# A change to a kernel

A Trainium2 kernel in raw Bass. Each change is traced through the code before it is run; then its result is given, and at the end why.

## The inputs

From the reference program:

~~~python
D_MODEL = 1024
BATCH = 1
SEQ = 512
DEPTH = 2
GRID_W = 64
CTX_LEN = 256
EPS = 1e-6
POOL_WINDOWS = (2, 4, 8, 16)
POOL_GROUPS = len(POOL_WINDOWS)
POOL_GROUP_DIM = D_MODEL // 8
POOL_WIDTH = POOL_GROUPS * POOL_GROUP_DIM
SGU_HEADS = 4
SGU_HEAD_DIM = D_MODEL // 8
SGU_WIDTH = SGU_HEADS * SGU_HEAD_DIM
CHUNK = 128
AB_IN = 2 * POOL_WIDTH + 3 * SGU_WIDTH
AB_MIX = POOL_WIDTH + SGU_WIDTH
FNET_HEADS = 4
FNET_HEAD_DIM = D_MODEL // 8
FNET_WIDTH = FNET_HEADS * FNET_HEAD_DIM
MLA_HEADS = 8
QK_NOPE = 64
QK_ROPE = 32
V_DIM = 64
Q_LORA = D_MODEL // 4
KV_LORA = D_MODEL // 8
MLA_WIDTH = MLA_HEADS * V_DIM
CD_IN = 2 * FNET_WIDTH + Q_LORA + KV_LORA + QK_ROPE + MLA_WIDTH
CD_MIX = FNET_WIDTH + MLA_WIDTH
ROPE_AXIS = QK_ROPE // 2
ROPE_BASE = 10000.0
Q_BLOCK = 128
ALPHA = (2 * DEPTH) ** 0.25
BETA = (8 * DEPTH) ** -0.25
N_EVEN = (DEPTH + 1) // 2
N_ODD = DEPTH // 2
DEPTH_2 = 1
MEM_LEN = 256
NEG_INF = -1e30
CONV_WIDTH = 512
CONV_KERNEL = 31
NSA_HEADS = 8
def setup_inputs(seed=0):
    out = dict(first_inputs(seed))
    for name, value in second_inputs(seed + 1).items():
        if name != "x":
            out[name + "_2"] = value
    return out
def setup_inputs(seed=0):
    import zlib
    import numpy as np
    out = dict(_drawn_inputs(seed))
    spreads = {}
    factors = {'ctx': 8.0,
     'c_ctx': 8.0,
     'ab_b_mod': 8.0,
     'ab_pool_scale': 8.0,
     'ab_sgu_b': 8.0,
     'ab_ln_b': 5.016,
     'cd_b_mod': 8.0,
     'cd_q_norm': 8.0,
     'cd_kv_norm': 8.0,
     'cd_w_q_up': 8.0,
     'cd_w_kv_up': 4.739,
     'cd_ln_b': 4.885,
     'mix_norm_g_2': 6.101,
     'conv_dw_b_2': 3.562,
     'conv_ln_g_2': 6.211,
     'conv_ln_b_2': 7.481,
     'cmp_pos_2': 8.0,
     'cmp_b1_2': 8.0,
     'cmp_b2_2': 8.0,
     'mem_q_norm_g_2': 8.0,
     'mem_kv_norm_g_2': 8.0,
     'peer_norm_g_2': 8.0,
     'peer_w_q_2': 4.14,
     'peer_sub_keys_2': 4.157,
     'peer_u_2': 4.603,
     'peer_v_2': 4.144,
     'final_norm_g_2': 2.823}
    for name, (base, spread) in spreads.items():
        noise = np.random.default_rng([zlib.crc32(name.encode()), seed]).standard_normal(out[name].shape)
        drawn = base * np.exp(spread * noise) if base else spread * noise
        out[name] = __import__('jax').numpy.asarray(drawn.astype(out[name].dtype))
    for name, factor in factors.items():
        out[name] = (out[name] * factor).astype(out[name].dtype)
    return out
~~~

## The kernel

This version passes the check below. Parts that the changes do not touch are left out, as marked.

~~~python
import numpy as np
import concourse.bass as bass
from concourse import mybir
from contextlib import ExitStack
D, L, LC, P = 1024, 512, 256, 128
T = L + LC
KC = D // P
EPS = 1e-6
ALPHA = 4 ** 0.25
NEG = -1e30
SEGS = [(0, L), (L, LC)]
POOL_WINDOWS = (2, 4, 8, 16)
HEADS, QK, DV = 8, 96, 64
N_CMP = 31
# ... lines 15 to 18 left out
N_ROWS = 16 * ITEMS
QUERY_ITEMS = 5
# ... lines 21 to 27 stand in the diff
VEC_SIZES = [("cond", 16), ("ab_b_mod", 24), ("cd_b_mod", 24), ("pool_scale", 4), ("ab_ln_g", 8), ("ab_ln_b", 8),
             ("cd_ln_g", 8), ("cd_ln_b", 8), ("q_norm", 2), ("kv_norm", 1), ("mix_g", 8), ("memq_g", 8),
# ... lines 30 to 48 left out
    def turn(self, n, avoid=()):
        out = []
        for _ in range(n):
            while self.next in avoid:
                self.next = (self.next + 1) % 8
            out.append(self.take(self.next))
            self.next = (self.next + 1) % 8
        return out
    def align(self):
        self.next = 0
def build(nc, a, out):
# ... lines 60 to 64 left out
    AX = mybir.AxisListType.X
    ctx = ExitStack()
    with ctx:
        def sem(name):
            return ctx.enter_context(nc.semaphore(name))
# ... lines 70 to 79 stand in the diff
            v = arena[:, int(kb * KB):int(kb * KB) + n]
            if dt is not None:
                v = v.bitcast(dt)
            if len(shape) == 2:
                v = v.rearrange("p (a b) -> p a b", b=shape[1])
            elif len(shape) == 3:
                v = v.rearrange("p (a b c) -> p a b c", b=shape[1], c=shape[2])
            elif len(shape) == 4:
                v = v.rearrange("p (a b c d) -> p a b c d", b=shape[1], c=shape[2], d=shape[3])
            return v
# ... lines 90 to 93 left out
        def vc(name, i=0, n=1):
            return vec[:, vcol[name] + i:vcol[name] + i + n]
# ... lines 96 to 102 stand in the diff
        H = area(72, KC, T)
        SQ = H
        A_tok = area(96, 6, 512)
        V_tok = area(108, 6, 512)
        GA = area(120, 4, T)
        GB = area(132, 4, T)
        MIX1 = area(120, 8, T)
        U1 = area(144, 4, T)
# ... lines 111 to 116 stand in the diff
        MODR_GATE = area(191, D)
        MODR_CD = area(96, 3 * D)
        KT = area(96, HEADS, T)
# ... lines 120 to 137 left out
        NEWTON = ctx.enter_context(nc.sbuf_tensor("newton", [P, 1024], fp32))
# ... lines 139 to 146 left out
        QR = area(104, 4, L)
# ... lines 148 to 168 left out
        RS2 = area(185, L)
# ... lines 170 to 206 left out
        mod_cd = sm(48).rearrange("p (c s) -> p c s", s=2)
        cond = sm(16).rearrange("p (k s) -> p k s", s=2)
        stats = sm(24 * 6).rearrange("p (n s) -> p n s", s=6)
        mv = sm(48).rearrange("p (n s) -> p n s", s=2)
        sgu_rstd = sm(24)
        sgu_var = sm(24)
# ... lines 213 to 224 left out
        tidf = sm(32)
        best = sm(16)
        nbest = sm(1)
        pos = sm(16).bitcast(u32)
        pa = sm(16).bitcast(u32)
        pb = sm(16).bitcast(u32)
        paf = sm(16)
        pbf = sm(16)
# ... lines 233 to 238 stand in the diff
        eps_col = sm(1)
        bank_full = [sem(f"bank_full{b}") for b in range(8)]
        bank_free = [sem(f"bank_free{b}") for b in range(8)]
        w_full = [sem(f"w_full{s}") for s in range(RING)]
        names = """w_used small_loaded inputs_loaded const_ready dve_step cond_ready mod_ab_ready mod_cd_ready
            h1_dve h1_act x_scaled sgu_stats sgu_var sgu_sqrt vn_ready ug_ready ab_const_loaded residual
            centered squared rstd_ready scaled norm_ready h_ready fft_const_loaded mla_const_loaded
            lora_sq lora_ready k_rope_ready p_max p_ready pt_used nsa_const_loaded pos_loaded angles cos_sin rooted
# ... lines 247 to 253 stand in the diff
            return psum[p0:p1, j[0] * 512 + lo:j[0] * 512 + lo + n]
        def claim(pe, j):
# ... lines 256 to 259 left out
        def full(eng, j):
            eng.wait_ge(bank_full[j[0]], j[1])
        def freed(ins, j):
            ins.then_inc(bank_free[j[0]], 1)
        def read_out(eng, jobs):
            last = {}
            for b, n in jobs:
                last[b] = max(n, last.get(b, 0))
            for b, n in last.items():
                eng.wait_ge(bank_free[b], n)
        J = Jobs()
        j_mod_ab_rows = J.turn(4)
        j_mod_ab = J.turn(1)
        j_ab_tok = J.turn(12)
# ... lines 274 to 287 stand in the diff
        j_kr = J.turn(2)
        j_fin = J.turn(4)
# ... lines 290 to 314 left out
        j_cd_out = J.turn(8, [mean_cd[0][0]])
        j_pos = J.turn(1)
        j_ln_cd = [mean_cd, J.turn(1)]
        j_pos += J.turn(1)
        j_rms_mix = J.turn(1)
# ... lines 320 to 329 left out
        j_vct = J.turn(1)
# ... lines 331 to 390 left out
        def _(sp):
            sp.dma_start(vec[:, :], a["vec"]).then_inc(S["small_loaded"], 16)
            sp.dma_start(rows[:, :], a["rows"]).then_inc(S["small_loaded"], 16)
            sp.dma_start(ident[:, :], a["ident"]).then_inc(S["small_loaded"], 16)
            def load(b, slot):
                sp.dma_start(wring[:, slot, :, :, :].rearrange("p a k m -> p (a k m)"), a["weights"][b, :, :])\
                  .then_inc(w_full[slot], 16)
# ... lines 398 to 412 left out
            for t in range(4):
                sp.wait_ge(S["fin_ready"], t + 1)
                sp.dma_start(out[t * P:(t + 1) * P, :], HTT[:, t, :]).then_inc(S["out_stored"], 16)
            sp.wait_ge(S["out_stored"], 64)
        @block.tensor
        def _(pe):
# ... lines 419 to 424 left out
            def feat(j, w, src, lo, n, m=P, ready=None):
                claim(pe, j)
                kc = KC
                for k in range(kc):
                    if ready is not None:
                        pe.wait_ge(S["h_ready"], ready + k + 1)
                    ins = mm(bank(j, n, p1=m), w[:, k, 0:m], src[:, k, lo:lo + n], start=(k == 0), stop=(k == kc - 1))
                done(ins, j)
            def modulation_rows(name, jobs, blocks=range(6)):
                for b in blocks:
                    w = weights(name, b)
                    claim(pe, jobs[b])
                    for k in range(KC):
                        for half in range(2):
                            ins = mm(bank(jobs[b], 256, 256 * half, 64 * half, 64 * half + 2), cond[:, k, :],
                                     w[:, 2 * half:2 * half + 2, k, :], start=(k == 0), stop=(k == KC - 1))
                    done(ins, jobs[b])
                    release_block(jobs[b])
# ... lines 443 to 448 left out
            def release_block(job):
                pe.wait_ge(bank_full[job[0]], job[1])
                pe.sem_inc(S["w_used"], 1)
# ... lines 452 to 469 left out
            def norm_sum(job, src, lo, n, kc, ready, r0):
                claim(pe, job)
                for k in range(kc):
                    pe.wait_ge(ready, r0 + k + 1)
                    ins = mm(bank(job, n), ones[:, :], src[:, k, lo:lo + n], start=(k == 0), stop=(k == kc - 1))
                done(ins, job)
# ... lines 476 to 480 left out
            for half in range(2):
                w = weights("ab_in", half)
                for t in range(6):
# ... lines 484 to 487 left out
                    for k in range(KC):
                        if (half, t) == (0, 0):
                            pe.wait_ge(S["h1_dve"], k + 1)
                        ins = mm(bank(j), H[:, k, t * P:(t + 1) * P], w[:, :, k, :], start=(k == 0), stop=(k == KC - 1))
                    done(ins, j)
                release_block(j)
            for b in range(3):
                w = weights("ab_in", 2 + b)
                for c in range(4):
# ... lines 497 to 503 stand in the diff
                    j = j_pool[2 * g + s]
                    claim(pe, j)
                    for t in range(tiles):
                        src = [q for q in (t - 1, t, t + 1) if 0 <= q < tiles]
                        for q in src:
                            m = 3 if q == t - 1 else 4 if q == t + 1 else (0 if t == 0 else 2 if t == tiles - 1 else 1)
                            ins = mm(bank(j, P, t * P), A_tok[:, first + q, g * P:(g + 1) * P], POOLM[:, g, m, :],
# ... lines 511 to 516 stand in the diff
                    read_out(pe, [j_pool[2 * g + s]])
                    claim(pe, j)
                    done(mm(bank(j, n), POOLW[:, g, :], D1[:, g, lo:lo + n], start=True, stop=True), j)
            modulation_columns(j_gate_rows, j_gate[0], MODR_GATE, 8)
            pe.wait_ge(S["vn_ready"], 24)
            for h in range(4):
                for s, (tiles, first) in enumerate(((4, 0), (2, 4))):
# ... lines 524 to 551 stand in the diff
                w = weights("cd_in", b)
                for c in range(4):
                    feat(jobs[c], w[:, c, :, :], H, 0, L)
# ... lines 555 to 557 left out
            mm(bank(j_lora[0]), ones[:, :], CQSQ[0][:, :], start=True, stop=False)
            done(mm(bank(j_lora[0]), ones[:, :], CQSQ[1][:, :], start=False, stop=True), j_lora[0])
# ... lines 560 to 628 left out
            def values1(i):
# ... lines 630 to 641 left out
                if qt == 3:
                    done(ins, jo)
                    pe.wait_ge(bank_full[jo[0]], jo[1])
                    pe.sem_inc(S["pt_used"], 1)
# ... lines 646 to 693 left out
            for kv in range(2):
                j = j_hid[kv]
                claim(pe, j)
                for lp in range(16):
                    src = KC2[:, kv, :, 2 * lp:2 * lp + 16 * (N_CMP - 1) + 1:16]
                    ins = mm(bank(j, 2 * N_CMP), CMPW1[:, kv, lp, :], src, start=(lp == 0), stop=(lp == 15))
# ... lines 700 to 702 left out
            for g in range(2):
                ins = mm(bank(j_kct[0], N_CMP, p0=64 * g, p1=64 * g + 64), CMPW2[:, 0, :], HD[:, 0, N_CMP * g:N_CMP * (g + 1)],
                         start=True, stop=True)
# ... lines 706 to 712 stand in the diff
            read_out(pe, j_v2 + j_kct + j_vct + j_qr2 + j_kr2)
            def cmp_scores(hh):
# ... lines 715 to 754 left out
            def values2(i):
# ... lines 756 to 762 left out
                if i % 16 == 15:
                    done(ins, jo)
                    pe.wait_ge(bank_full[jo[0]], jo[1])
                    pe.sem_inc(S["pt_used"], 1)
# ... lines 767 to 827 left out
            def mq_sum(c):
                pe.wait_ge(S["squared"], 36 + c + 1)
# ... lines 830 to 833 left out
            pe.wait_ge(S["h_ready"], 32)
# ... lines 835 to 854 left out
            def values3(i):
# ... lines 856 to 867 left out
                if qt == 3:
                    pe.wait_ge(bank_full[jo[0]], jo[1])
                    pe.sem_inc(S["pt_used"], 1)
# ... lines 871 to 882 left out
            def pe_sum(c):
                pe.wait_ge(S["squared"], 44 + c + 1)
# ... lines 885 to 894 left out
            def query_steps(h, first, last):
                w = weights("peer_q", h // 2)
                for n in range(first, last):
# ... lines 898 to 901 left out
                    if (h, p) == (0, 0):
                        pe.wait_ge(S["h_ready"], 32 + k + 1)
# ... lines 904 to 920 left out
            def weighted_rows(b):
                for i in BATCHES[b]:
# ... lines 923 to 933 left out
                    if r == 127:
                        pe.wait_ge(bank_full[j_y[t][1][0]], j_y[t][1][1])
                        pe.sem_inc(S["row_used"], 1)
                    else:
                        ins.then_inc(S["row_used"], 1)
# ... lines 939 to 957 left out
        def _(act):
            fn = nc.scalar.activation
# ... lines 960 to 964 left out
            def modulation_rows_out(job, b, dst):
                for half in range(2):
                    col = b * 512 + 256 * half
                    copy_out(job, dst[0:2, col:col + 256], 256, p0=64 * half, p1=64 * half + 2, free=(half == 1), lo=256 * half)
            act.wait_ge(S["small_loaded"], 48)
            fn(cond[:, :, :].rearrange("p k s -> p (k s)"), vc("cond", 0, 16), ACT.Silu).then_inc(S["cond_ready"], 1)
# ... lines 971 to 980 left out
            for k in range(KC):
                fn(X[:, k, :], X[:, k, :], ACT.Copy, scale=ALPHA).then_inc(S["x_scaled"], 1)
            for t in range(6):
                copy_out(j_ab_tok[t], A_tok[:, t, :])
            for t in range(6):
                copy_out(j_ab_tok[6 + t], V_tok[:, t, :])
# ... lines 987 to 997 stand in the diff
                for k in range(kc):
                    if ready is not None:
                        act.wait_ge(ready, r0 + k + 1)
# ... lines 1001 to 1027 stand in the diff
                fn(CQSQ[c][:, :], CQ[:, c, :], ACT.Square).then_inc(S["lora_sq"], 1)
            fn(LSQ[:, :], CKV[:, :], ACT.Square).then_inc(S["lora_sq"], 1)
            for c in range(4):
                copy_out(j_fin[c], F_IN[:, c, :])
            for jobs, dst in ((j_fg, FG), (j_dg, DG)):
                for c in range(4):
                    copy_out(jobs[c], dst[:, c, :], func=ACT.Silu)
            root(j_lora[0], RSQ[:, :], L)
# ... lines 1036 to 1056 left out
            def pt_out(i0, i, j, dst, n, ring=2):
                if i >= ring:
                    act.wait_ge(S["pt_used"], i0 + i - ring + 1)
                copy_out(j, dst, n)
# ... lines 1061 to 1063 left out
            for i in range(N1 + 1):
                if i < N1:
                    after(i, j_pt1)
# ... lines 1067 to 1082 stand in the diff
                copy_out(j_cb[c], SB2[:, c, :], func=ACT.Sigmoid)
            for c in range(4):
                copy_out(j_q2[c], QN[:, c, :])
            for kv in range(2):
                j = j_k2[kv]
                for g in range(2):
                    copy_out(j, KC2[0:64, kv, g, :], p0=64 * g, p1=64 * g + 64, free=False)
                    copy_out(j, KC2[64:128, kv, g, 0:L - 1], n=L - 1, lo=1, p0=64 * g, p1=64 * g + 64, free=(g == 1))
# ... lines 1091 to 1095 left out
            for kv in range(2):
                read_out(act, [j_pos[kv]])
                full(act, j_hid[kv])
                freed(fn(HD[:, kv, 0:2 * N_CMP], bank(j_hid[kv], 2 * N_CMP), ACT.Gelu_apprx_tanh,
                         bias=cmp_bias[:, kv:kv + 1]), j_hid[kv])
# ... lines 1101 to 1104 left out
            def cmp_exp(hh):
                act.wait_ge(S["cmp_shifted"], hh + 1)
                fn(PC[:, :, 0:N_CMP], PC[:, :, 0:N_CMP], ACT.Exp, scale=0.125).then_inc(S["cmp_exp"], 1)
# ... lines 1108 to 1111 left out
            def exp2(i):
# ... lines 1113 to 1116 left out
                fn(P2[:, i % 4, 0:n], SM[:, i % 4, 0:n], ACT.Exp, bias=nmx[:, i % 8:i % 8 + 1], scale=0.125,
                   accum_out=rsum[:, i % 8:i % 8 + 1]).then_inc(S["p_exp"], 1)
# ... lines 1119 to 1125 left out
            for i in range(65):
# ... lines 1127 to 1134 left out
                if i == 1:
                    act.wait_ge(S["mem_loaded"], 16)
                    for k in range(KC):
                        fn(MEMSQ[:, k, :], MEMT[:, k, :], ACT.Square).then_inc(S["mem_sq"], 1)
# ... lines 1139 to 1150 left out
                if i == 49:
                    for c in range(4):
                        act.wait_ge(S["scaled"], 24 + c + 1)
                        fn(CACC[:, c, :], CACC[:, c, :], ACT.Silu, bias=vc("conv_ln_b", c), scale=vc("conv_ln_g", c))\
                            .then_inc(S["mix_conv"], 1)
            for k in range(KC):
                read_out(act, [j_out2[k]])
                fn(SQ[:, k, 0:L], X[:, k, 0:L], ACT.Square).then_inc(S["squared"], 1)
# ... lines 1159 to 1178 left out
            for k in range(KC):
                read_out(act, [j_mo[k]])
                fn(SQ[:, k, 0:L], X[:, k, 0:L], ACT.Square).then_inc(S["squared"], 1)
# ... lines 1182 to 1196 left out
            def topk_exp(n):
                act.wait_ge(S["topk_max"], n + 1)
                fn(gexp[:, :], best[:, :], ACT.Exp, bias=nbest[:, :], accum_out=gsum[:, :]).then_inc(S["topk_exp"], 1)
            def activate(b):
# ... lines 1201 to 1203 left out
                fn(x, x, ACT.Gelu_apprx_tanh).then_inc(S["gelu_done"], 1)
            def diagonals(b):
                act.wait_ge(S["wgt_ready"], b + 1)
                for i in BATCHES[b]:
                    if i >= 4:
                        act.wait_ge(S["row_used"], i - 3)
                    n, e = divmod(i, 16)
                    fn(DIAG[i % 4], ident[:, :], ACT.Copy, scale=GATES[:, n, e:e + 1]).then_inc(S["diag_ready"], 1)
            def square(t):
                act.wait_ge(S["y_free"], t + 1)
                fn(JUNK[:, :], HTT[:, t, :], ACT.Square, accum_out=fsq[:, t:t + 1]).then_inc(S["fin_sq"], 1)
# ... lines 1215 to 1250 left out
        def _(dve):
            steps = [0]
            v = nc.vector
            def link(ins):
                steps[0] += 1
                ins.then_inc(S["dve_step"], 1)
                dve.wait_ge(S["dve_step"], steps[0])
# ... lines 1258 to 1262 left out
            v.memset(ones[:, :], 1.0).then_inc(S["const_ready"], 1)
            def modulation_sums(job, bias, dst, first, n):
                full(dve, job)
                ins = v.tensor_tensor(dst[:, first:first + n, :], bank(job, 2 * n).rearrange("p (c s) -> p c s", s=2),
                                      vc(bias, first, n).rearrange("p (c o) -> p c o", o=1).to_broadcast([P, n, 2]), ALU.add)
                freed(ins, job)
                read_out(dve, [job])
            def modulation(job, bias, dst, ready, n=24):
                modulation_sums(job, bias, dst, 0, n)
                v.tensor_scalar(dst[:, 8:16, :], dst[:, 8:16, :], 1.0, None, ALU.add).then_inc(ready, 1)
            dve.wait_ge(S["small_loaded"], 48)
            modulation(j_mod_ab[0], "ab_b_mod", mod_ab, S["mod_ab_ready"], 16)
            dve.wait_ge(S["mod_ab_ready"], 1)
            dve.wait_ge(S["inputs_loaded"], 16)
            for k in range(KC):
                v.tensor_scalar(H[:, k, 0:L], X[:, k, 0:L], mod_ab[:, 8 + k, 0:1], mod_ab[:, k, 0:1], ALU.mult, ALU.add)\
                    .then_inc(S["h1_dve"], 1)
            read_out(dve, j_ab_tok[6:])
# ... lines 1281 to 1291 stand in the diff
            dve.wait_ge(S["sgu_sqrt"], 1)
            link(v.reciprocal(sgu_rstd[:, :], sgu_rstd[:, :]))
            link(v.tensor_scalar(sgu_var[:, :], mv[:, :, 1], EPS, None, ALU.add))
            link(newton(sgu_rstd[:, :], sgu_var[:, :], sgu_tmp[:, :]))
            for t in range(6):
                for h in range(4):
                    i = 4 * t + h
# ... lines 1299 to 1304 stand in the diff
                j = j_pool[i]
                full(dve, j)
                freed(v.tensor_copy(D1[:, g, lo:lo + n], bank(j, n)), j)
            read_out(dve, j_ab_feat[0:8])
            for i in range(8):
                g, s = divmod(i, 2)
                lo, n = SEGS[s]
                j = j_poolw[i]
                full(dve, j)
                freed(v.scalar_tensor_tensor(out=GA[:, g, lo:lo + n], in0=bank(j, n), scalar=vc("pool_scale", g),
# ... lines 1315 to 1326 stand in the diff
                    j = j_ab_out[2 * c + s]
                    full(dve, j)
                    freed(v.scalar_tensor_tensor(out=X[:, c, lo:lo + n], in0=bank(j, n), scalar=mod_ab[:, 16 + c, s:s + 1],
                                                 in1=X[:, c, lo:lo + n], op0=ALU.mult, op1=ALU.add), j)
            counts = {"centered": 0, "rooted": 0, "rstd": 0, "scaled": 0, "h": 0}
            def center(j, buf, lo, n, kc, size):
                full(dve, j)
                for k in range(kc):
                    ins = v.scalar_tensor_tensor(out=buf[:, k, lo:lo + n], in0=bank(j, n), scalar=-1.0 / size,
                                                 in1=buf[:, k, lo:lo + n], op0=ALU.mult, op1=ALU.add)
                    ins.then_inc(S["centered"], 1)
                counts["centered"] += kc
                dve.wait_ge(S["centered"], counts["centered"])
                freed(v.tensor_copy(spare_col[:, :], bank(j, 1)), j)
            def variance(j, size, n):
                full(dve, j)
                freed(v.tensor_scalar(NEWTON[:, 0:n], bank(j, n), 1.0 / size, EPS, ALU.mult, ALU.add), j)
                read_out(dve, [j])
# ... lines 1345 to 1351 stand in the diff
            def invert(j, rs, size, n=L):
                variance(j, size, n)
                inverse(rs, n)
            def scale(rs, buf, lo, n, kc):
                for k in range(kc):
                    v.tensor_tensor(buf[:, k, lo:lo + n], buf[:, k, lo:lo + n], rs, ALU.mult).then_inc(S["scaled"], 1)
                counts["scaled"] += kc
            def rms_apply(rs, gain, src, dst, n, kc=KC):
                for k in range(kc):
                    v.scalar_tensor_tensor(out=dst[:, k, 0:n], in0=src[:, k, 0:n], scalar=vc(gain, k), in1=rs,
                                           op0=ALU.mult, op1=ALU.mult).then_inc(S["h_ready"], 1)
                counts["h"] += kc
# ... lines 1364 to 1382 stand in the diff
            for c in range(2):
                v.scalar_tensor_tensor(out=CQ[:, c, :], in0=CQ[:, c, :], scalar=vc("q_norm", c), in1=RSQ[:, :],
                                       op0=ALU.mult, op1=ALU.mult).then_inc(S["lora_ready"], 1)
            for lo, n in SEGS:
                v.scalar_tensor_tensor(out=CKV[:, lo:lo + n], in0=CKV[:, lo:lo + n], scalar=vc("kv_norm"),
# ... lines 1388 to 1407 left out
            def row_max(i, j, n, scale):
# ... lines 1409 to 1411 left out
                v.tensor_scalar(nmx[:, c:c + 1], mx[:, c:c + 1], -scale, None, ALU.mult).then_inc(S["p_max"], 1)
            def normalise(i, j, buf, gate=None):
# ... lines 1414 to 1417 left out
                if gate is None:
                    v.tensor_scalar(buf, buf, rinv[:, c:c + 1], None, ALU.mult).then_inc(S["p_ready"], 1)
                else:
                    v.tensor_scalar(buf, buf, rinv[:, c:c + 1], gate, ALU.mult, ALU.mult).then_inc(S["p_ready"], 1)
            row_max(0, j_s1[0], T, QK ** -0.5)
            row_max(1, j_s1[1], T, QK ** -0.5)
            for i in range(N1):
                normalise(i, j_s1[i], PB[:, i % 2, :])
                if i + 2 < N1:
                    row_max(i + 2, j_s1[i + 2], T, QK ** -0.5)
                if i % 8 == 3 and i > 3:
                    j = j_o1[i // 8 - 1]
                    full(dve, j)
                    freed(v.tensor_tensor(DG[:, i // 8 - 1, :], bank(j), DG[:, i // 8 - 1, :], ALU.mult), j)
# ... lines 1432 to 1447 stand in the diff
            c2 = float(np.float32(TWO_PI - c1))
            c3 = float(np.float32(TWO_PI - c1 - c2))
            PI = float(np.nextafter(np.float32(np.pi), np.float32(0)))
            dve.wait_ge(S["pos_loaded"], 16)
            link(v.tensor_copy(ANG[:, :], POSI[:, :]))
            link(v.tensor_scalar(ANG[:, :], ANG[:, :], vc("inv_freq"), None, ALU.mult))
            link(v.tensor_scalar(ANK[:, :], ANG[:, :], 1.0 / TWO_PI, MAGIC, ALU.mult, ALU.add))
            link(v.tensor_scalar(ANK[:, :], ANK[:, :], MAGIC, None, ALU.subtract))
            for c in (c1, c2, c3):
                link(v.scalar_tensor_tensor(out=ANG[:, :], in0=ANK[:, :], scalar=-c, in1=ANG[:, :], op0=ALU.mult, op1=ALU.add))
            v.tensor_scalar(ANG[:, :], ANG[:, :], PI, -PI, ALU.min, ALU.max).then_inc(S["angles"], 1)
            dve.wait_ge(S["angles"], 1)
            link(v.tensor_scalar(ANK[:, :], ANG[:, :], np.pi / 2, None, ALU.is_gt))
# ... lines 1461 to 1467 stand in the diff
                j = j_pos[kv]
                full(dve, j)
                freed(v.tensor_tensor(cmp_bias[:, kv:kv + 1], bank(j, 1), vc("cmp_b1", kv), ALU.add), j)
# ... lines 1471 to 1494 left out
            for n_, j in enumerate(j_qr2 + j_kr2):
                raw = QN[:, n_, :] if n_ < 4 else (KS, KW)[n_ - 4][:, :]
                dst = QR[:, n_, :] if n_ < 4 else raw
# ... lines 1498 to 1503 left out
            def cmp_shift(hh):
# ... lines 1505 to 1513 left out
                v.tensor_tensor(pc, pc, cmx[:, :].rearrange("p (t o) -> p t o", o=1).to_broadcast([P, 4, N_CMP]),
                                ALU.subtract).then_inc(S["cmp_shifted"], 1)
# ... lines 1516 to 1536 left out
            dve.wait_ge(S["mask_loaded"], 16)
# ... lines 1538 to 1540 left out
            for i in range(64):
# ... lines 1542 to 1544 left out
                dve.wait_ge(S["p_exp"], i + 1)
# ... lines 1546 to 1645 left out
            def dots(b):
                for i in BATCHES[b]:
                    dve.wait_ge(row_full[ROW_PLACE[i]], 16 * ROW_USE[i])
                    u = ROW[ROW_PLACE[i]][:, 0:D]
                    v.tensor_tensor_reduce(out=u, in0=u, in1=HNT[:, i // 128, :], scale=1.0, scalar=0.0,
                                           op0=ALU.mult, op1=ALU.add, accum_out=DOTS[:, i:i + 1]).then_inc(S["u_dotted"], 1)
# ... lines 1652 to 1657 left out
            def add_y(t):
# ... lines 1659 to 1663 left out
                dve.sem_inc(S["y_free"], 1)
# ... lines 1665 to 1700 left out
        def _(pool):
            g = nc.gpsimd
            def load(dst, name, ready):
                pool.dma_start(dst, a[name]).then_inc(S[ready], 16)
            def flat2(x):
                return x.rearrange("p a b -> p (a b)")
# ... lines 1707 to 1709 left out
            load(flat2(X[:, :, :]), "xin", "inputs_loaded")
            pool.wait_ge(S["h1_dve"], KC)
# ... lines 1712 to 1725 stand in the diff
            load(flat2(FNETW[:, :, :]), "fnet_w", "fft_const_loaded")
            read_out(pool, j_krr + j_kr)
# ... lines 1728 to 1731 left out
            load(POSI[:, :], "positions", "pos_loaded")
# ... lines 1733 to 1750 left out
            for i in range(N_ROWS):
# ... lines 1752 to 1754 left out
                if ROW_BEFORE[i] is not None:
                    pool.wait_ge(S["row_used"], ROW_BEFORE[i] + 1)
# ... lines 1757 to 1777 left out
        lo, hi = np.clip(t - w // 2, 0, L), np.clip(t + w - w // 2, 0, L)
# ... lines 1779 to 1810 left out
def kernel(**inputs):
# ... lines 1812 to 1820 left out
    q2 = np.concatenate([w2[:, 1024 + 64 * h:1088 + 64 * h] for h in heads], axis=1)
    kv2 = [w2[:, 1536 + P * n:1664 + P * n] for n in range(6)]
    mats = [
# ... lines 1824 to 1831 stand in the diff
                        pad(np.concatenate([kv2[3], kv2[5], w2[:, 2304:2328]], axis=1), 512)], axis=1),
        i["w_mem_k_2"][0], i["w_mem_v_2"][0][:, 0:512],
        np.concatenate([out2[0:512]] + [out2[512 + 64 * h:576 + 64 * h] for h in heads], axis=0),
        i["w_mem_v_2"][0][:, 512:D], i["w_mem_q_2"][0], i["w_mem_o_2"][0], i["peer_w_q_2"][0],
    ]
    kvup = i["cd_w_kv_up"][0].reshape(P, HEADS, 2, 64)
    x, cx = i["x"][0], i["ctx"][0]
# ... lines 1839 to 1841 left out
    vecs = {
# ... lines 1843 to 1849 left out
        "conv_w": i["conv_dw_w_2"][0].reshape(TAPS, 4, P).transpose(2, 1, 0).reshape(P, 4 * TAPS),
        "conv_b": columns(i["conv_dw_b_2"][0]), "conv_ln_g": columns(i["conv_ln_g_2"][0]),
        "conv_ln_b": columns(i["conv_ln_b_2"][0]), "cmp_b1": i["cmp_b1_2"][0].T,
        "cmp_b2": np.concatenate([i["cmp_b2_2"][0, 0], i["cmp_b2_2"][0, 0]])[:, None],
        "inv_freq": c.pop("inv_freq"), "cmp_valid": c.pop("cmp_valid"), "iota16": c.pop("iota16"),
    }
# ... lines 1856 to 1862 stand in the diff
        "sgu_w": i["ab_sgu_w"][0].transpose(2, 0, 1).reshape(P, -1),
        "w_q_up": rows_of(i["cd_w_q_up"][0], 2),
        "w_kv_up": kvup.transpose(0, 2, 1, 3).reshape(P, D),
        "fnet_w": rows_of(i["cd_fnet_w"][0], 4),
        "cmp_w1": i["cmp_w1_2"][0].reshape(2, 16, P, P).transpose(2, 0, 1, 3).reshape(P, -1),
        "cmp_w2": i["cmp_w2_2"][0].transpose(1, 0, 2).reshape(P, -1),
        "cmp_pos": i["cmp_pos_2"][0].reshape(2, 16, P).transpose(2, 0, 1).reshape(P, -1),
# ... lines 1870 to 1885 left out
~~~

## The check

Each version is built for the chip and then run in the instruction-level simulator with its race detector on. The run must end, and the outputs must be finite and agree with the reference within bounds. A version can fail by a data race, a semaphore race, a deadlock, NaN or inf, wrong values, a read of memory that it has not written, or a refusal by the build. The simulator fills memory that was never written with NaN and refuses most reads of bytes that still belong to an earlier tile.

## Change 1, to the kernel above

~~~diff
--- before.py
+++ after.py
@@ -21,7 +21,7 @@
 BATCHES = [range(i, i + 2) for i in range(0, 16 * QUERY_ITEMS, 2)] + [range(i, i + 4) for i in range(16 * QUERY_ITEMS, N_ROWS, 4)]
 ITEM_BATCHES = [[b for b, rows_ in enumerate(BATCHES) if rows_[0] // 16 == n] for n in range(ITEMS)]
 ROW_KB = [48, 56, 64, 176, 184, 0, 8, 16, 24, 32, 40, 128, 136]
-BLOCKS = [("ab_mod", 4), ("ab_in", 5), ("ab_gate", 2), ("ab_out", 2), ("cd_mod", 6), ("cd_in", 4), ("cd_out", 2), ("in2", 5),
+BLOCKS = [("ab_mod", 4), ("ab_in", 5), ("ab_gate", 2), ("cd_mod_lo", 3), ("ab_out", 2), ("cd_mod_hi", 3), ("cd_in", 4), ("cd_out", 2), ("in2", 5),
           ("mem_k", 2), ("mem_v_lo", 1), ("out2", 2), ("mem_v_hi", 1), ("mem_q", 2), ("mem_o", 2), ("peer_q", 4)]
 N_BLOCKS = sum(n for _, n in BLOCKS)
 BLOCK_SLOT = [b % RING if b < N_BLOCKS - 2 else (b - 2) % RING for b in range(N_BLOCKS)]
@@ -70,10 +70,10 @@
         KB = 256
         arena = ctx.enter_context(nc.sbuf_tensor("arena", [P, 195 * KB + 64], fp32))
         vec = ctx.enter_context(nc.sbuf_tensor("vec", [P, N_VEC], fp32))
-        rows = ctx.enter_context(nc.sbuf_tensor("rows", [1, 576], fp32))
+        rows = ctx.enter_context(nc.sbuf_tensor("rows", [1, 64], fp32))
         ident = ctx.enter_context(nc.sbuf_tensor("ident", [P, P], fp32))
         ones = ctx.enter_context(nc.sbuf_tensor("ones", [P, P], fp32))
-        small = ctx.enter_context(nc.sbuf_tensor("small", [P, 928], fp32))
+        small = ctx.enter_context(nc.sbuf_tensor("small", [P, 976], fp32))
         psum = ctx.enter_context(nc.psum_tensor("psum", [P, 8 * 512], fp32))
         def area(kb, *shape, dt=None):
             n = int(np.prod(shape))
@@ -96,7 +96,7 @@
         scol = [0]
         def sm(n):
             scol[0] += n
-            assert scol[0] <= 928
+            assert scol[0] <= 976
             return small[:, scol[0] - n:scol[0]]
         wring = area(0, RING, 4, KC, P)
         X = area(48, KC, T)
@@ -111,6 +111,7 @@
         POOLM = area(156, 4, 5, P)
         POOLW = area(166, 4, P)
         SGUW = area(168, 4, P)
+        SGUB = area(173, 4, P)
         RS1 = area(170, T)
         D1 = area(72, 4, T)
         MODR_AB = area(144, 2 * D)
@@ -233,6 +234,10 @@
         exf = sm(32)
         gexp = sm(16)
         gsum = sm(1)
+        fold_g = sm(16).rearrange("p (k s) -> p k s", s=2)
+        fold_b = sm(16).rearrange("p (k s) -> p k s", s=2)
+        alpha_g = sm(8)
+        alpha_b = sm(8)
         fsq = sm(4)
         frt = sm(4)
         ftmp = sm(4)
@@ -247,7 +252,7 @@
             uc_ready conv_pad conv_tap conv_y cmp_exp cmp_ready cmp_pt_used mix_conv
             mem_loaded mem_sq mem_ready subk_loaded fin_loaded idx_ready select_step topk_max topk_exp u_dotted
             gelu_done wgt_ready diag_ready y_full y_free fin_sq fin_sqrt fin_ready
-            out_stored row_used p_exp cmp_shifted mask_loaded""".split()
+            out_stored sgu_biased ug_biased row_used p_exp cmp_shifted mask_loaded""".split()
         S = {n: sem(n) for n in names}
         row_full = [sem(f"row_full{i}") for i in range(len(ROW_KB))]
         def bank(j, n=512, lo=0, p0=0, p1=P):
@@ -274,14 +279,15 @@
         j_ab_feat = J.turn(24)
         j_pool = J.turn(8)
         j_gate_rows = J.turn(2)
+        j_mod_cd_rows = J.turn(3)
         j_poolw = J.turn(8)
         j_gate = J.turn(1)
         j_sgu = J.turn(8)
         mean_ab = J.turn(2)
         j_ab_out = J.turn(16, [j[0] for j in mean_ab])
-        j_mod_cd_rows = J.turn(4, [j[0] for j in mean_ab])
+        j_mod_cd_rows += J.turn(2, [j[0] for j in mean_ab])
         j_ln_ab = [mean_ab, J.turn(2)]
-        j_mod_cd_rows += J.turn(2)
+        j_mod_cd_rows += J.turn(1)
         j_mod_cd = J.turn(1)
         j_cq = J.turn(2)
         j_ckv = J.turn(2)
@@ -497,7 +503,7 @@
                     for s, (lo, n) in enumerate(SEGS):
                         feat(j_ab_feat[8 * b + 2 * c + s], w[:, c, :, :], H, lo, n)
                 release_block(j_ab_feat[8 * b + 7])
-            pe.wait_ge(S["ab_const_loaded"], 48)
+            pe.wait_ge(S["ab_const_loaded"], 64)
             read_out(pe, j_ab_tok)
             for g in range(4):
                 for s, (tiles, first) in enumerate(((4, 0), (2, 4))):
@@ -511,6 +517,7 @@
                                      start=(q == src[0]), stop=(q == src[-1]))
                     done(ins, j)
             modulation_rows("ab_gate", j_gate_rows, range(2))
+            modulation_rows("cd_mod_lo", j_mod_cd_rows[0:3], range(3))
             for g in range(4):
                 for s, (lo, n) in enumerate(SEGS):
                     j = j_poolw[2 * g + s]
@@ -524,28 +531,27 @@
                     j = j_sgu[2 * h + s]
                     claim(pe, j)
                     for t in range(tiles):
-                        mm(bank(j, P, t * P), ones[0:1, :], rows[0:1, h * P:(h + 1) * P], start=True, stop=False)
                         ins = mm(bank(j, P, t * P), V_tok[:, first + t, h * P:(h + 1) * P], SGUW[:, h, :],
-                                 start=False, stop=True)
+                                 start=True, stop=True)
                     done(ins, j)
-            read_out(pe, j_poolw + j_sgu)
+            read_out(pe, j_poolw)
+            pe.wait_ge(S["sgu_biased"], 8)
             def ab_mean(c):
                 for s, (lo, n) in enumerate(SEGS):
                     read_out(pe, [j_ab_out[2 * c + s]])
                     sum_step(j_ln_ab[0][s], X, lo, n, c)
             output("ab_out", j_ab_out, MIX1, SEGS, ab_mean)
-            modulation_rows("cd_mod", j_mod_cd_rows, range(0, 4))
-            for s, (lo, n) in enumerate(SEGS):
-                norm_sum(j_ln_ab[1][s], SQ, lo, n, KC, S["squared"], KC * s)
-            modulation_rows("cd_mod", j_mod_cd_rows, range(4, 6))
+            modulation_rows("cd_mod_hi", j_mod_cd_rows[3:6], range(0, 3))
+            norm_sum(j_ln_ab[1][0], SQ, 0, L, KC, S["squared"], 0)
             modulation_columns(j_mod_cd_rows, j_mod_cd[0], MODR_CD)
+            norm_sum(j_ln_ab[1][1], SQ, L, LC, KC, S["squared"], KC)
             w = weights("cd_in", 0)
             for c in range(2):
                 feat(j_cq[c], w[:, c, :, :], H, 0, L, ready=0 if c == 0 else None)
-            pe.wait_ge(S["h_ready"], 16)
             for s, (lo, n) in enumerate(SEGS):
+                if s == 1:
+                    pe.wait_ge(S["h_ready"], 16)
                 feat(j_ckv[s], w[:, 2, :, :], H, lo, n)
-            for s, (lo, n) in enumerate(SEGS):
                 feat(j_kr[s], w[:, 3, :, :], H, lo, n, m=32)
             release_block(j_kr[1])
             for b, jobs in ((1, j_fin), (2, j_fg), (3, j_dg)):
@@ -706,7 +712,7 @@
             done(ins, j_kct[0])
             claim(pe, j_vct[0])
             for g in range(2):
-                mm(bank(j_vct[0], 64, 64 * g, p1=N_CMP), ones[0:1, 0:N_CMP], rows[0:1, 512:576], start=True, stop=False)
+                mm(bank(j_vct[0], 64, 64 * g, p1=N_CMP), ones[0:1, 0:N_CMP], rows[0:1, 0:64], start=True, stop=False)
                 ins = mm(bank(j_vct[0], 64, 64 * g, p1=N_CMP), HD[:, 1, N_CMP * g:N_CMP * (g + 1)], CMPW2[:, 1, :],
                          start=False, stop=True)
             done(ins, j_vct[0])
@@ -987,11 +993,11 @@
             for c in range(4):
                 for s, (lo, n) in enumerate(SEGS):
                     copy_out(j_ab_feat[2 * c + s], GA[:, c, lo:lo + n], n, ACT.Silu)
+            act.wait_ge(S["sgu_var"], 24)
+            fn(sgu_rstd[:, :], mv[:, :, 1], ACT.Sqrt, bias=eps_col[:, :]).then_inc(S["sgu_sqrt"], 1)
             for c in range(4):
                 for s, (lo, n) in enumerate(SEGS):
                     copy_out(j_ab_feat[16 + 2 * c + s], GB[:, c, lo:lo + n], n, ACT.Silu)
-            act.wait_ge(S["sgu_var"], 24)
-            fn(sgu_rstd[:, :], mv[:, :, 1], ACT.Sqrt, bias=eps_col[:, :]).then_inc(S["sgu_sqrt"], 1)
             for b in range(2):
                 modulation_rows_out(j_gate_rows[b], b, MODR_GATE)
             def squares(dst, src, lo, n, kc, ready=None, r0=0):
@@ -1001,27 +1007,29 @@
                     fn(dst[:, k, lo:lo + n], src[:, k, lo:lo + n], ACT.Square).then_inc(S["squared"], 1)
             def root(j, dst, n):
                 read_out(act, [j])
-                fn(dst, NEWTON[:, 0:n], ACT.Sqrt).then_inc(S["rooted"], 1)
-            def gain_bias(lo, n, g, b, kc, buf, r0):
-                for k in range(kc):
-                    act.wait_ge(S["scaled"], r0 + k + 1)
-                    fn(buf[:, k, lo:lo + n], buf[:, k, lo:lo + n], ACT.Identity, bias=vc(b, k), scale=vc(g, k))\
-                        .then_inc(S["norm_ready"], 1)
+                fn(dst, NEWTON[:, 0:n], ACT.Abs_reciprocal_sqrt).then_inc(S["rooted"], 1)
+            for b in range(3):
+                modulation_rows_out(j_mod_cd_rows[b], b, MODR_CD)
             for s, (lo, n) in enumerate(SEGS):
                 squares(SQ, X, lo, n, KC, S["centered"], KC * s)
-            for b in range(4):
+            for b in range(3, 5):
                 modulation_rows_out(j_mod_cd_rows[b], b, MODR_CD)
-            for s, (lo, n) in enumerate(SEGS):
-                root(j_ln_ab[1][s], RS1[:, lo:lo + n], n)
-            for b in range(4, 6):
+            for b in range(5, 6):
                 modulation_rows_out(j_mod_cd_rows[b], b, MODR_CD)
-            for s, (lo, n) in enumerate(SEGS):
-                gain_bias(lo, n, "ab_ln_g", "ab_ln_b", KC, X, KC * s)
+            root(j_ln_ab[1][0], RS1[:, 0:L], L)
+            act.wait_ge(S["mod_cd_ready"], 1)
+            def modulated(s, lo, n):
+                for k in range(KC):
+                    act.wait_ge(S["scaled"], KC * s + k + 1)
+                    fn(H[:, k, lo:lo + n], X[:, k, lo:lo + n], ACT.Identity, bias=fold_b[:, k, s:s + 1],
+                       scale=fold_g[:, k, s:s + 1]).then_inc(S["h_ready"], 1)
+            modulated(0, 0, L)
+            root(j_ln_ab[1][1], RS1[:, L:T], LC)
+            modulated(1, L, LC)
             for c in range(2):
                 copy_out(j_cq[c], CQ[:, c, :])
             for s, (lo, n) in enumerate(SEGS):
                 copy_out(j_ckv[s], CKV[:, lo:lo + n], n)
-            for s, (lo, n) in enumerate(SEGS):
                 copy_out(j_kr[s], KR[0:32, lo:lo + n], n, p1=32)
             read_out(act, j_cq + j_ckv)
             for c in range(2):
@@ -1067,16 +1075,17 @@
                     soft_exp(i, PB[:, i % 2, :], T, QK ** -0.5, j_s1[i])
                 if i >= 1:
                     pt_out(0, i - 1, j_pt1[i - 1], PTB[(i - 1) % 4][:, :], T, ring=4)
-            squares(SQ, X, 0, L, KC, S["centered"], 16)
-            root(j_ln_cd[1][0], RS2[:, :], L)
-            gain_bias(0, L, "cd_ln_g", "cd_ln_b", KC, X, 16)
-            act.wait_ge(S["norm_ready"], 24)
-            squares(SQ, X, 0, L, KC)
-            root(j_rms_mix[0], RS2[:, :], L)
             act.wait_ge(S["angles"], 1)
             fn(SIN[:, :], ANG[:, :], ACT.Sin).then_inc(S["cos_sin"], 1)
             act.wait_ge(S["angles"], 2)
             fn(COS[:, :], ANK[:, :], ACT.Sin).then_inc(S["cos_sin"], 1)
+            squares(SQ, X, 0, L, KC, S["centered"], 16)
+            root(j_ln_cd[1][0], RS2[:, :], L)
+            for k in range(KC):
+                act.wait_ge(S["scaled"], 16 + k + 1)
+                fn(SQ[:, k, 0:L], X[:, k, 0:L], ACT.Square, bias=vc("cd_ln_b", k), scale=vc("cd_ln_g", k))\
+                    .then_inc(S["squared"], 1)
+            root(j_rms_mix[0], RS2[:, :], L)
             for c in range(4):
                 copy_out(j_ca[c], CA[:, c, :])
             for c in range(4):
@@ -1281,11 +1290,6 @@
             for t in range(6):
                 for h in range(4):
                     v.bn_stats(stats[:, 4 * t + h, :], V_tok[:, t, h * P:(h + 1) * P]).then_inc(S["sgu_stats"], 1)
-            for c in range(4):
-                for s, (lo, n) in enumerate(SEGS):
-                    j = j_ab_feat[8 + 2 * c + s]
-                    full(dve, j)
-                    freed(v.tensor_copy(U1[:, c, lo:lo + n], bank(j, n)), j)
             dve.wait_ge(S["sgu_stats"], 24)
             for i in range(24):
                 v.bn_aggr(mv[:, i, :], stats[:, i, :]).then_inc(S["sgu_var"], 1)
@@ -1299,6 +1303,11 @@
                     vs = V_tok[:, t, h * P:(h + 1) * P]
                     v.tensor_scalar(vs, vs, mv[:, i, 0:1], sgu_rstd[:, i:i + 1], ALU.subtract, ALU.mult)\
                         .then_inc(S["vn_ready"], 1)
+            for c in range(4):
+                for s, (lo, n) in enumerate(SEGS):
+                    j = j_ab_feat[8 + 2 * c + s]
+                    full(dve, j)
+                    freed(v.tensor_copy(U1[:, c, lo:lo + n], bank(j, n)), j)
             for i in range(8):
                 g, s = divmod(i, 2)
                 lo, n = SEGS[s]
@@ -1315,12 +1324,22 @@
                                              in1=GA[:, g, lo:lo + n], op0=ALU.mult, op1=ALU.mult), j)
             modulation_sums(j_gate[0], "ab_b_mod", mod_ab, 16, 8)
             dve.wait_ge(S["ug_ready"], 4)
+            def gate_bias(i):
+                h, s = divmod(i, 2)
+                lo, n = SEGS[s]
+                dve.wait_ge(S["ug_biased"], h + 1)
+                read_out(dve, [j_sgu[i]])
+                v.tensor_tensor(GB[:, h, lo:lo + n], GB[:, h, lo:lo + n], U1[:, h, lo:lo + n], ALU.add)\
+                    .then_inc(S["sgu_biased"], 1)
             for i in range(8):
                 h, s = divmod(i, 2)
                 lo, n = SEGS[s]
                 j = j_sgu[i]
                 full(dve, j)
                 freed(v.tensor_tensor(GB[:, h, lo:lo + n], bank(j, n), GB[:, h, lo:lo + n], ALU.mult), j)
+                if i:
+                    gate_bias(i - 1)
+            gate_bias(7)
             dve.wait_ge(S["x_scaled"], KC)
             for c in range(8):
                 for s, (lo, n) in enumerate(SEGS):
@@ -1345,7 +1364,6 @@
             def inverse(rs, n):
                 counts["rooted"] += 1
                 dve.wait_ge(S["rooted"], counts["rooted"])
-                link(v.reciprocal(rs, rs))
                 newton(rs, NEWTON[:, 0:n], NEWTON[:, 512:512 + n]).then_inc(S["rstd_ready"], 1)
                 counts["rstd"] += 1
                 dve.wait_ge(S["rstd_ready"], counts["rstd"])
@@ -1364,19 +1382,26 @@
             read_out(dve, j_ab_out)
             for s, (lo, n) in enumerate(SEGS):
                 center(j_ln_ab[0][s], X, lo, n, KC, D)
-            for s, (lo, n) in enumerate(SEGS):
-                invert(j_ln_ab[1][s], RS1[:, lo:lo + n], D, n)
-                scale(RS1[:, lo:lo + n], X, lo, n, KC)
-            modulation(j_mod_cd[0], "cd_b_mod", mod_cd, S["mod_cd_ready"])
-            dve.wait_ge(S["mod_cd_ready"], 1)
-            for s, (lo, n) in enumerate(SEGS):
-                for k in range(KC):
-                    dve.wait_ge(S["norm_ready"], KC * s + k + 1)
-                    v.tensor_scalar(H[:, k, lo:lo + n], X[:, k, lo:lo + n], mod_cd[:, 8 + k, s:s + 1],
-                                    mod_cd[:, k, s:s + 1], ALU.mult, ALU.add).then_inc(S["h_ready"], 1)
-            dve.wait_ge(S["h_ready"], 16)
+            variance(j_ln_ab[1][0], D, L)
+            modulation_sums(j_mod_cd[0], "cd_b_mod", mod_cd, 0, 24)
+            link(v.tensor_scalar(mod_cd[:, 8:16, :], mod_cd[:, 8:16, :], 1.0, None, ALU.add))
+            def per_chunk(name):
+                return vc(name, 0, KC).rearrange("p (k o) -> p k o", o=1).to_broadcast([P, KC, 2])
+            link(v.tensor_tensor(fold_b[:, :, :], mod_cd[:, 8:16, :], per_chunk("ab_ln_b"), ALU.mult))
+            v.tensor_tensor(fold_g[:, :, :], mod_cd[:, 8:16, :], per_chunk("ab_ln_g"), ALU.mult)
+            link(v.tensor_tensor(fold_b[:, :, :], fold_b[:, :, :], mod_cd[:, 0:8, :], ALU.add))
+            v.tensor_scalar(alpha_g[:, :], vc("ab_ln_g", 0, KC), ALPHA, None, ALU.mult)
+            link(v.tensor_scalar(alpha_b[:, :], vc("ab_ln_b", 0, KC), ALPHA, None, ALU.mult))
+            dve.sem_inc(S["mod_cd_ready"], 1)
+            inverse(RS1[:, 0:L], L)
+            scale(RS1[:, 0:L], X, 0, L, KC)
+            variance(j_ln_ab[1][1], D, LC)
+            inverse(RS1[:, L:T], LC)
+            scale(RS1[:, L:T], X, L, LC, KC)
             for k in range(KC):
-                v.tensor_scalar(X[:, k, 0:L], X[:, k, 0:L], ALPHA, None, ALU.mult).then_inc(S["residual"], 1)
+                dve.wait_ge(S["h_ready"], k + 1)
+                v.tensor_scalar(X[:, k, 0:L], X[:, k, 0:L], alpha_g[:, k:k + 1], alpha_b[:, k:k + 1], ALU.mult, ALU.add)\
+                    .then_inc(S["residual"], 1)
             invert(j_lora[0], RSQ[:, :], 256)
             invert(j_lora[1], RSKV[:, 0:L], P)
             invert(j_lora[2], RSKV[:, L:T], P, LC)
@@ -1432,16 +1457,6 @@
             j = j_o1[3]
             full(dve, j)
             freed(v.tensor_tensor(DG[:, 3, :], bank(j), DG[:, 3, :], ALU.mult), j)
-            dve.wait_ge(S["residual"], KC)
-            for c in range(8):
-                j = j_cd_out[c]
-                full(dve, j)
-                freed(v.scalar_tensor_tensor(out=X[:, c, 0:L], in0=bank(j), scalar=mod_cd[:, 16 + c, 0:1],
-                                             in1=X[:, c, 0:L], op0=ALU.mult, op1=ALU.add), j)
-            read_out(dve, j_cd_out)
-            center(j_ln_cd[0][0], X, 0, L, KC, D)
-            invert(j_ln_cd[1][0], RS2[:, :], D)
-            scale(RS2[:, :], X, 0, L, KC)
             MAGIC = 1.5 * 2.0 ** 23
             TWO_PI = 2 * np.pi
             c1 = 6.28125
@@ -1461,7 +1476,21 @@
             link(v.scalar_tensor_tensor(out=ANK[:, :], in0=ANK[:, :], scalar=-TWO_PI, in1=ANG[:, :], op0=ALU.mult, op1=ALU.add))
             link(v.tensor_scalar(ANK[:, :], ANK[:, :], np.pi / 2, None, ALU.add))
             v.tensor_scalar(ANK[:, :], ANK[:, :], PI, -PI, ALU.min, ALU.max).then_inc(S["angles"], 1)
-            dve.wait_ge(S["norm_ready"], 24)
+            dve.wait_ge(S["residual"], KC)
+            for c in range(8):
+                j = j_cd_out[c]
+                full(dve, j)
+                freed(v.scalar_tensor_tensor(out=X[:, c, 0:L], in0=bank(j), scalar=mod_cd[:, 16 + c, 0:1],
+                                             in1=X[:, c, 0:L], op0=ALU.mult, op1=ALU.add), j)
+            read_out(dve, j_cd_out)
+            center(j_ln_cd[0][0], X, 0, L, KC, D)
+            invert(j_ln_cd[1][0], RS2[:, :], D)
+            scale(RS2[:, :], X, 0, L, KC)
+            for k in range(KC):
+                dve.wait_ge(S["squared"], 24 + k + 1)
+                v.tensor_scalar(X[:, k, 0:L], X[:, k, 0:L], vc("cd_ln_g", k), vc("cd_ln_b", k), ALU.mult, ALU.add)\
+                    .then_inc(S["norm_ready"], 1)
+            dve.wait_ge(S["norm_ready"], KC)
             invert(j_rms_mix[0], RS2[:, :], D)
             rms_apply(RS2[:, :], "mix_g", X, H, L)
             for kv in range(2):
@@ -1712,14 +1741,20 @@
             load(flat3(POOLM[:, :, :, :]), "pool_band", "ab_const_loaded")
             load(flat2(POOLW[:, :, :]), "pool_w", "ab_const_loaded")
             load(flat2(SGUW[:, :, :]), "sgu_w", "ab_const_loaded")
+            load(flat2(SGUB[:, :, :]), "sgu_b", "ab_const_loaded")
             load(flat2(WQUP[:, :, :]), "w_q_up", "mla_const_loaded")
             load(WKVUP[:, :], "w_kv_up", "mla_const_loaded")
             load(flat2(ROPE[:, :, :]), "rope", "mla_const_loaded")
             load(RROT[:, :], "rope_swap", "mla_const_loaded")
             load(DFTC[:, :], "dft_c", "fft_const_loaded")
-            read_out(pool, j_ab_feat[8:])
             for c in range(4):
+                read_out(pool, j_ab_feat[8 + 2 * c:10 + 2 * c] + j_ab_feat[16 + 2 * c:18 + 2 * c])
                 g.tensor_tensor(GB[:, c, :], U1[:, c, :], GB[:, c, :], ALU.mult).then_inc(S["ug_ready"], 1)
+                pool.wait_ge(S["ug_ready"], c + 1)
+                pool.wait_ge(S["ab_const_loaded"], 64)
+                g.tensor_tensor(U1[:, c, :].rearrange("p (t i) -> p t i", i=P), GB[:, c, :].rearrange("p (t i) -> p t i", i=P),
+                                SGUB[:, c, :].rearrange("p (o i) -> p o i", o=1).to_broadcast([P, 6, P]), ALU.mult)\
+                    .then_inc(S["ug_biased"], 1)
             full(pool, j_ab_out[14])
             full(pool, j_ab_out[15])
             load(flat3(DFTL[:, :, :, :]), "dft_l", "fft_const_loaded")
@@ -1824,8 +1859,9 @@
         i["ab_w_mod"][0][:, 0:2 * D],
         np.concatenate([ab[:, 0:512], ab[:, 1536:2048], ab[:, 512:1024], ab[:, 1024:1536], ab[:, 2048:2560]], axis=1),
         i["ab_w_mod"][0][:, 2 * D:3 * D],
+        i["cd_w_mod"][0][:, 0:3 * 512],
         i["ab_w_out"][0],
-        i["cd_w_mod"][0],
+        i["cd_w_mod"][0][:, 3 * 512:3 * D],
         np.concatenate([pad(cd[:, 1024:1440], 512), cd[:, 0:512], cd[:, 512:1024], cd[:, 1440:1952]], axis=1),
         i["cd_w_out"][0],
         np.concatenate([w2[:, 0:1024], q2, kv2[0], kv2[1], kv2[2], kv2[4],
@@ -1856,7 +1892,8 @@
     arrays = {
         "weights": np.concatenate([chunks(m) for m in mats], axis=0),
         "vec": np.concatenate([vecs[n] for n, _ in VEC_SIZES], axis=1),
-        "rows": np.concatenate([i["ab_sgu_b"][0].reshape(-1), i["cmp_b2_2"][0, 1]])[None, :],
+        "rows": i["cmp_b2_2"][0, 1][None, :],
+        "sgu_b": np.broadcast_to(i["ab_sgu_b"][0].reshape(1, -1), (P, 4 * P)),
         "xin": tok.reshape(T, KC, P).transpose(2, 1, 0).reshape(P, KC * T),
         "mem": i["mem_2"][0].reshape(LC, KC, P).transpose(2, 1, 0).reshape(P, KC * LC),
         "pool_w": i["ab_pool_w"][0].transpose(1, 0, 2).reshape(P, -1),
~~~

### Trace

1. Hunks in order.
 - BLOCKS: cd_mod is split into cd_mod_lo (3 blocks, before ab_out) and cd_mod_hi (3 blocks, after it).
 - `rows` shrinks to 64 columns, `small` grows to 976, and `SGUB = area(173, 4, P)` is new.
 - `fold_g`, `fold_b`, `alpha_g`, `alpha_b` and semaphores `sgu_biased`, `ug_biased` are new; the job turns are reshuffled.
 - PE: `ab_const_loaded` goes from 48 to 64, cd_mod_lo rows come early, the sgu bias matmul goes, a `sgu_biased` wait is added, and norm_sum and the h_ready waits are reordered.
 - ACT: the sgu sqrt moves earlier, roots become `Abs_reciprocal_sqrt`, `gain_bias` is removed, ACT writes H, and Sin moves earlier.
 - DVE: the U1 copies move later, `gate_bias` and the folded affine are added, residual uses alpha_g/alpha_b, and the angles move before the cd_out residual.
 - Pool: loads SGUB, and adds a second multiply per head that writes U1.
 - Host: weights are split, rows are reduced, and `sgu_b` is broadcast to P rows.

2. Weight order. PE consumes ab_gate, cd_mod_lo, ab_out, cd_mod_hi, which is the new BLOCKS order, and mats lists `[:, 0:3 * 512]`, ab_w_out, `[:, 3 * 512:3 * D]`. Block count is still 3+3=6. The slices `j_mod_cd_rows[0:3]` and `[3:6]` are indexed by b=0..2, and ACT writes columns b*512 for b=0..5. They agree.

3. Space. SGUB is 4*128*4 = 2 KiB, so 173..175 KiB. SGUW is 168..170 and RS1 is 768*4 = 3 KiB, 170..173. The next printed neighbour is ROW_KB 176. `small` gains 48 columns, exactly 16+16+8+8. `rows` loses 512 columns. Printed areas do not collide.

4. Does early MODR_CD overwrite A_tok? Both start at 96 KiB and span 12 KiB, to 108. PE issues every pool matmul before cd_mod_lo, and ACT's copies of rows 0..2 follow that job's `done`. The Trainium skill's TensorE page states that MATMULs start and complete in program order, so the pool reads are over. V_tok begins at 108 and is untouched.

5. Banks. Turns before mean_ab are 4+1+12+24+8+2+3+8+1+8 = 71, so mean_ab takes banks 7 and 0. j_ab_out cycles through 1..6 sixteen times and ends at 4. Rows 3,4 take 5,6; the variance jobs take 7,0; row 5 takes 1; j_mod_cd takes 2. PE issues rows 3,4,5, variance 0, columns, variance 1, all on different banks, so the changed issue order does not invert a chain inside a bank.

6. Can the moved sqrt deadlock? ACT frees j_ab_feat 0..7, then waits sgu_var 24. DVE reaches the 24 bn_aggr without waiting for U1 jobs. PE stalls on feats 8..15 until DVE passes sgu_sqrt, which ACT gives before the GB copies. No cycle.

7. Bias loads. There are four DMAs on ab_const_loaded, 4*16 = 64, and both PE and Pool wait for 64. The count is the full one.

8. Gate path. Pool for c: waits for U1 and GB copies of c, then writes `GB[:, c, :]` with ug_ready, waits `ug_ready` c+1, then issues the second tensor_tensor, reading GB[:, c, :] and SGUB and writing U1[:, c, :] with ug_biased. Operands are all SBUF, legal for Pool. DVE then does `dve.wait_ge(S["ug_ready"], 4)`, and for i: `full(dve, j)`, writes GB[:, h, lo:lo+n] in place, then calls gate_bias(i-1).

9. Does anything hold DVE's overwrite of GB until Pool's second multiply has read it? Trip i=0, h=0: ug_ready 4 comes from the first multiply of c=3. Pool issues the bias multiply of c=0 earlier; each Q7 core finishes its share of one instruction before starting the next, so the fourth completion covers bias multiplies 0..2. Heads 0 to 2 are covered that way.

10. Trip i=6, h=3, n=512. The bias multiply of c=3 is issued only after `pool.wait_ge(S["ug_ready"], 4)`, the same value that releases DVE. So ug_ready 4 cannot cover it. DVE's other waits before i=6: gate_bias(0..4) wait ug_biased at 1,1,2,2,3. gate_bias(5) follows the i=6 write and also wants only 3. `ug_biased` >= 4 first appears in gate_bias(6), called after the i=7 write. Thus the writes to GB[:, 3, 0:512] and GB[:, 3, 512:768] both precede any wait for that read.

11. Could PE supply the order through `full(dve, j_sgu[6])`? PE's path to it waits ab_const_loaded, vn_ready 24, pool jobs, gate rows and bank claims. Those jobs are drained by ACT and DVE; Pool cannot touch PSUM, and PE's first wait on sgu_biased is after all sgu matmuls. The hidden lines in `claim` concern bank_free. The printed code supplies no Pool-to-DVE edge after the c=3 bias multiply. This is an unordered read (Pool) and write (DVE). DVE has eleven earlier instructions to run, so in time the read probably ends first, but timing is not an order.

12. Folded affine. `link` after the +1 makes mod_cd visible; fold_b's first product is linked before use; fold_g and alpha_g precede linked DVE instructions on a strict FIFO. `dve.sem_inc(S["mod_cd_ready"], 1)` follows a wait on the last completion. ACT waits it before reading fold_g and fold_b. The algebra, (1+scale)*g and (1+scale)*b+shift, is right; X becomes ALPHA*(g*x+b) after h_ready k+1, when ACT has read it.

13. SQ and H alias. ACT writes H[:, :, 0:512] after root of variance 0, whose NEWTON copy waited on PE's norm_sum 0. Segment 1 likewise waits for its own root. PE's norm_sum 1 reads only columns 512..767. NEWTON is rewritten by variance 1 only after inverse 0 waits for rstd_ready. Ordered.

14. cd norm. Squares bring squared to 24, then 32; DVE rewrites X chunk k after squared 24+k+1, and norm_ready totals 8, matching its wait. ANG, SIN and COS placements are in left-out lines, so their earlier use cannot be settled.

15. `Abs_reciprocal_sqrt` replaces Sqrt plus reciprocal, and newton refines it; the Trainium skill does not say whether that function is offered, so nothing is charged to it.

16. Weighing: counts, banks and algebra hold. The only fault the printed code establishes is step 10, Pool's read of GB[:, 3, :] against DVE's writes at i=6 and 7, present on every schedule as a missing edge. The forecast is that the race detector reports it. The residual doubt is whether the detector demands an edge or only observes overlap.

Verdict before the run: it fails with a data race (chance of passing: 30 in 100).

### Result

The version failed with a data race.

~~~text
RaceCondition: Single-core race (core 0)
WRITE(arena) without proper synchronization with prior op READ(arena) which is Pool instruction #23, but this WRITE is only synchronized with Pool instructions through #22.
Prior Instruction I-14766 :  PL TensorTensor wait:S[ab_const_loaded]>=64 out=[dt.float32@arena_set+39168:[[49984, 128], [1, 768]]] in=[dt.float32@arena_set+36096:[[49984, 128], [1, 768]], dt.float32@arena_set+44672:[[49984, 128], [0, 6], [1, 128]]] op=AluOpType.mult  update:S[ug_biased]++1
Current Instruction I-9578 : DVE TensorTensor wait:S[bank_full5]>=9 out=[dt.float32@arena_set+36096:[[49984, 128], [1, 512]]] in=[dt.float32@psum_set+2560:[[4096, 128], [1, 512]], dt.float32@arena_set+36096:[[49984, 128], [1, 512]]] op=AluOpType.mult  update:S[bank_free5]++1
~~~

## Trying a fix

Step 10 found this fault: element 36096 is `GB[:, 3, :]`, Pool #23 the bias multiply of c=3, and the 512-column DVE write trip i=6, covered only through #22. The single `ug_ready` wait must become `ug_biased` >= 4, which orders both writes to head 3.

~~~diff
--- before.py
+++ after.py
@@ -1324,5 +1324,5 @@
                                              in1=GA[:, g, lo:lo + n], op0=ALU.mult, op1=ALU.mult), j)
             modulation_sums(j_gate[0], "ab_b_mod", mod_ab, 16, 8)
-            dve.wait_ge(S["ug_ready"], 4)
+            dve.wait_ge(S["ug_biased"], 4)
             def gate_bias(i):
                 h, s = divmod(i, 2)
~~~

The fourth `ug_biased` increment follows all four bias multiplies, and each of those waited for its own `ug_ready`, so both the products and the reads of `GB` are ordered before DVE's first write. Pool needs only earlier feature copies and the 64 of `ab_const_loaded`, so no cycle arises. Counts and space stay put. The remaining risk is a fault hidden behind this one, chiefly the earlier `ANG` and `SIN` writes, whose placements are left out. Chance of passing: 77 in 100.

The patched version passed the check.

The run confirms that waiting for four `ug_biased` increments closes the race, and that the earlier angle writes hid no second fault the check could see; the patched version was not run on a chip. It cures the fault with more order than needed: DVE's trips for heads 0 to 2 no longer overlap the last bias multiply. The `h + 1` waits in `gate_bias` are now redundant. No other printed place shows the slip.

## Why change 1 failed

The deciding rule is that before an engine overwrites a buffer that another engine reads, a wait must cover the reader's completion, either through the reader's own increment or through one that is ordered after it; the architecture page of the Trainium skill says that engines run in parallel unless a semaphore orders them. Before the change there was no second Pool multiply, so the fourth `ug_ready` covered every Pool read of `GB`. A chip has the same missing edge. Whether bytes would be spoiled there is not run.

The trace in hindsight. The forecast was right, and step 10 decided it.

Step 6 is false in "PE stalls on feats 8..15 until DVE passes sgu_sqrt". Feats 8..15 take the banks of feats 0..7, which ACT frees before its `sgu_var` wait. The stall comes at feats 16..23, whose banks the moved `U1` copies free. The finding of no cycle stands.

The body of `claim` and the `ANG`, `SIN` and `COS` areas are left out, as steps 11 and 14 note. The patched version leaves the new order of the angles as it was and passes.

The result settles step 16's doubt: the detector demands an edge. The patched version keeps the `Abs_reciprocal_sqrt` lines of step 15.

To carry over. When a change adds a second reader of a buffer on one engine, check that any other engine which later overwrites the bytes waits first on that reader's completion, or on an increment ordered after it. A count that was already reached before the reader was issued does not cover it.
